# A change to a kernel

A Trainium2 kernel in raw Bass for eight cores. Each change is traced through the code before it is run; then its result is given, and at the end why.

## The inputs

From the reference program:

~~~python
D_MODEL = 1024
BATCH = 16
SEQ = 2048
DEPTH = 1
CHUNK = 64
Q_BLOCK = 128
N_MEM = 256
EPS = 1e-5
NEG_INF = -1e30
D_MIX = D_MODEL
MLA_HEADS = 8
MLA_NOPE = 64
MLA_ROPE = 32
MLA_V = 64
MLA_Q_RANK = 256
MLA_KV_RANK = 128
ROPE_THETA = 10000.0
SSD_HEADS = 8
SSD_HEADDIM = 64
SSD_INNER = SSD_HEADS * SSD_HEADDIM
SSD_GROUPS = 2
SSD_STATE = 128
SSD_CONV = 4
SSD_CONV_DIM = SSD_INNER + 2 * SSD_GROUPS * SSD_STATE
DT_MIN = 0.001
DT_MAX = 0.1
IN_COLS = MLA_Q_RANK + MLA_KV_RANK + MLA_ROPE + SSD_INNER + SSD_CONV_DIM + SSD_HEADS
XA_HEADS = 4
XA_HEAD_DIM = D_MODEL // XA_HEADS
N_EXPERT_GROUPS = 4
EXPERTS_PER_GROUP = 8
N_EXPERTS = N_EXPERT_GROUPS * EXPERTS_PER_GROUP
TOP_K = 2
D_EXPERT = 256
DEEPNORM_ALPHA = (2.0 * DEPTH) ** 0.25
DEEPNORM_BETA = (8.0 * DEPTH) ** -0.25
kernel_name = "hybrid_mla_ssd_hmoe_deepnorm"
def setup_inputs(seed: int = 0) -> dict:
    key = jax.random.key(seed)
    ks = jax.random.split(key, 40)
    L = DEPTH
    def nrm(k, shape, fan_in, scale=1.0):
        return jax.random.normal(k, shape, jnp.float32) * (scale * fan_in ** -0.5)
    def gain(k, n):
        return 1.0 + 0.02 * jax.random.normal(k, (L, n), jnp.float32)
    def small(k, shape):
        return 0.01 * jax.random.normal(k, shape, jnp.float32)
    dt0 = jnp.exp(jax.random.uniform(ks[9], (L, SSD_HEADS), jnp.float32,
                                     minval=math.log(DT_MIN), maxval=math.log(DT_MAX)))
    return {
        "x": jax.random.normal(ks[0], (BATCH, SEQ, D_MODEL), jnp.float32),
        "mem": jax.random.normal(ks[1], (BATCH, N_MEM, D_MODEL), jnp.float32),
        "w_in": nrm(ks[2], (L, D_MODEL, IN_COLS), D_MODEL),
        "mla_q_norm": gain(ks[3], MLA_Q_RANK),
        "w_q_up": nrm(ks[4], (L, MLA_Q_RANK, MLA_HEADS * (MLA_NOPE + MLA_ROPE)), MLA_Q_RANK),
        "mla_kv_norm": gain(ks[5], MLA_KV_RANK),
        "w_kv_up": nrm(ks[6], (L, MLA_KV_RANK, MLA_HEADS * (MLA_NOPE + MLA_V)), MLA_KV_RANK),
        "ssd_conv_w": nrm(ks[7], (L, SSD_CONV, SSD_CONV_DIM), SSD_CONV),
        "ssd_conv_b": small(ks[8], (L, SSD_CONV_DIM)),
        "ssd_dt_bias": dt0 + jnp.log(-jnp.expm1(-dt0)),
        "ssd_a_log": jnp.log(jax.random.uniform(ks[10], (L, SSD_HEADS), jnp.float32,
                                                minval=1.0, maxval=16.0)),
        "ssd_d": 1.0 + 0.1 * jax.random.normal(ks[11], (L, SSD_HEADS), jnp.float32),
        "ssd_norm": gain(ks[12], SSD_INNER),
        "w_out": nrm(ks[13], (L, D_MIX, D_MODEL), D_MIX, DEEPNORM_BETA),
        "ln1_g": gain(ks[14], D_MODEL),
        "ln1_b": small(ks[15], (L, D_MODEL)),
        "xa_wq": nrm(ks[16], (L, D_MODEL, D_MODEL), D_MODEL),
        "xa_wk": nrm(ks[17], (L, D_MODEL, D_MODEL), D_MODEL),
        "xa_wv": nrm(ks[18], (L, D_MODEL, D_MODEL), D_MODEL, DEEPNORM_BETA),
        "xa_wo": nrm(ks[19], (L, D_MODEL, D_MODEL), D_MODEL, DEEPNORM_BETA),
        "ln2_g": gain(ks[20], D_MODEL),
        "ln2_b": small(ks[21], (L, D_MODEL)),
        "router_group_w": nrm(ks[22], (L, D_MODEL, N_EXPERT_GROUPS), D_MODEL),
        "router_group_b": small(ks[23], (L, N_EXPERT_GROUPS)),
        "router_expert_w": nrm(ks[24], (L, D_MODEL, N_EXPERTS), D_MODEL),
        "router_expert_b": small(ks[25], (L, N_EXPERTS)),
        "expert_w_gate": nrm(ks[26], (L, N_EXPERTS, D_MODEL, D_EXPERT), D_MODEL),
        "expert_w_up": nrm(ks[27], (L, N_EXPERTS, D_MODEL, D_EXPERT), D_MODEL),
        "expert_w_down": nrm(ks[28], (L, N_EXPERTS, D_EXPERT, D_MODEL), D_EXPERT, DEEPNORM_BETA),
        "ln3_g": gain(ks[29], D_MODEL),
        "ln3_b": small(ks[30], (L, D_MODEL)),
    }
~~~

## The kernel

This version passes the check below. Parts that the changes do not touch are left out, as marked.

~~~python
import numpy as np
from contextlib import ExitStack
import concourse.bass as bass
import concourse.mybir as mybir
from concourse.bass_utils import run_bass_kernel_spmd
F32 = mybir.dt.float32
BF16 = mybir.dt.bfloat16
AF = mybir.ActivationFunctionType
ALU = mybir.AluOpType
N_CORES = 8
SEQ = 2048
D = 1024
NT = SEQ // 128
NG = SEQ // 512
ALPHA = 2.0 ** 0.25
EPS = 1e-5
NEXP = 32
class T:
    __slots__ = ("w", "r")
    def __init__(self):
        self.w = None
        self.r = {}
class Sched:
    def __init__(self, nc, es, n_dma=80):
        self.nc = nc
        self.eng = {"pe": nc.tensor, "act": nc.scalar, "dve": nc.vector, "pool": nc.gpsimd, "sp": nc.sync}
        self.sem = {k: es.enter_context(nc.semaphore("s_" + k)) for k in ("pe", "act", "dve", "pool")}
        self.cnt = {k: 0 for k in self.sem}
        self.dsem = [es.enter_context(nc.semaphore("d%d" % i)) for i in range(n_dma)]
        self.dcnt = [0] * n_dma
        n_cast = 16
        self.qslots = {"sp": list(range(0, (n_dma - n_cast) // 2)), "pool": list(range((n_dma - n_cast) // 2, n_dma - n_cast)),
                       "cast": list(range(n_dma - n_cast, n_dma))}
        self.qnext = {"sp": 0, "pool": 0, "cast": 0}
        self.seen = {}
        self.bregs = {}
    def _semof(self, key):
        return self.sem[key] if isinstance(key, str) else self.dsem[key]
    def _need(self, eng, reads, writes):
        need = {}
        def add(k, v):
            if k == eng:
                if eng == "pe":
                    return
                if self.cnt[eng] - v >= 4:
                    return
            if self.seen.get((eng, k), 0) >= v:
                return
            if need.get(k, 0) < v:
                need[k] = v
        for t in reads:
            if t.w is not None:
                add(*t.w)
        for t in writes:
            if t.w is not None:
                add(*t.w)
            for k, v in t.r.items():
                add(k, v)
        return need
    def _wait(self, eng, key, val):
        if self.seen.get((eng, key), 0) >= val:
            return
        self.eng[eng].wait_ge(self._semof(key), val)
        self.seen[(eng, key)] = val
    def _waits(self, eng, reads, writes):
        for k, v in self._need(eng, reads, writes).items():
            self._wait(eng, k, v)
# ... lines 68 to 75 left out
    def op(self, eng, reads, writes, emit):
        need = self._need(eng, reads, writes)
        keys = list(need)
        attach = keys[-1] if keys else None
        for k in keys[:-1]:
            self._wait(eng, k, need[k])
        r = emit()
        first, last = (r[0], r[-1]) if isinstance(r, list) else (r, r)
        if attach is not None:
            first._wait_ge(self._semof(attach), need[attach])
            self.seen[(eng, attach)] = need[attach]
        self.cnt[eng] += 1
        last.then_inc(self.sem[eng], 1)
        self._commit((eng, self.cnt[eng]), reads, writes)
    def dma(self, q, out, in_, reads=(), writes=(), out_off=None, in_off=None, bound=None, slots=None, cond=None):
        self._waits(q, reads, writes)
# ... lines 92 to 110 left out
    def barrier(self, engines=("pe", "act", "dve", "pool", "sp"), full=False):
        skip = () if full else set(self.qslots["cast"])
        for e in engines:
            for k in self.sem:
                if self.cnt[k] > 0:
                    self._wait(e, k, self.cnt[k])
# ... lines 117 to 119 left out
def v3(ap, b):
    return ap.rearrange("p (a b) -> p a b", b=b)
def build(n_seq=2, stop_after=None, dumps=()):
    nc = bass.Bass("TRN2", target_bir_lowering=False)
    def din(name, shape):
        return nc.dram_tensor(name, list(shape), F32, kind="ExternalInput").ap()
# ... lines 126 to 160 left out
    NTOK = n_seq * SEQ
    NTI = (2 * NTOK) // 128 + 31
# ... lines 163 to 171 left out
    YS = nc.dram_tensor("YS", [NTI * 128, D], BF16, kind="Internal").ap()
# ... lines 173 to 180 left out
    with es:
        S = Sched(nc, es)
        def sb(name, shape, dt):
            return es.enter_context(nc.sbuf_tensor(name, list(shape), dt))
        ident_bf = sb("ident_bf", [128, 128], BF16)
        ones_bf = sb("ones_bf", [128, 128], BF16)
        ones_f = sb("ones_f", [128, 128], F32)
        tri_f = sb("tri_f", [128, 128], F32)
# ... lines 189 to 200 left out
        dcol = sb("dcol_s", [128, 4], F32)
        ncol = sb("ncol_s", [128, 4], F32)
        rb = sb("rb_s", [128, 36], F32)
        rw = sb("rw_s", [128, 8 * 36], BF16)
        small = sb("small", [128, 512], F32)
# ... lines 206 to 222 left out
        tC = T()
        tLN = T()
        tSmall = T()
        A = sb("arenaA", [128, 16384], BF16)
        H = sb("arenaH", [128, 16384], F32)
        K = sb("arenaK", [128, 16384], BF16)
        W = sb("arenaW", [128, 24576], BF16)
        lnst = sb("lnst", [128, 64], F32)
        tLNS = [T() for _ in range(4)]
        lnstate = {"i": 0}
        PS = [es.enter_context(nc.psum_tensor("ps%d" % i, [128, 1024], F32)) for i in range(4)]
        PT_ = [T() for _ in range(8)]
        pstate = {"b": 0}
        class Bank:
            def __init__(self, ap, toks):
                self.ap = ap
                self.toks = toks
            @property
            def bf(self):
                return self.ap.bitcast(BF16)
        busy = set()
        def ps1(hold=False):
            b = pstate["b"]
            while b in busy:
                b = (b + 1) % 8
            pstate["b"] = (b + 1) % 8
            bk_ = Bank(PS[b // 2][:, (b % 2) * 512:(b % 2) * 512 + 512], [PT_[b]])
            bk_.idx = [b]
            if hold:
                busy.add(b)
            return bk_
        def ps2(hold=False):
# ... lines 255 to 265 left out
        def psrel(bk_):
            for b in bk_.idx:
                busy.discard(b)
        def Wf(lo, hi):
            return W[:, lo:hi].bitcast(F32)
# ... lines 271 to 274 left out
        def dump(name, ap, toks):
            if name in dump_d:
                S.dma("pool", out=dump_d[name], in_=ap, reads=toks)
# ... lines 278 to 305 left out
        def rstd_from(dst, src, scale, reads, writes, eps=EPS):
            S.op("act", reads, writes, lambda: nc.scalar.activation(out=dst, in_=src, func=AF.Ln, scale=scale, bias=eps))
            S.op("act", [], writes, lambda: nc.scalar.activation(out=dst, in_=dst, func=AF.Exp, scale=-0.5))
# ... lines 309 to 336 left out
        catT = v3(K[:, :], SEQ)
        hview = v3(H[:, :], D)
        tH2D = [T() for _ in range(GT)]
        for s in range(n_seq):
# ... lines 341 to 410 left out
            xsT = v3(Hb(4096, 8192), SEQ)
            BT = v3(Hb(8192, 10240), SEQ)
            CT = v3(Hb(10240, 12288), SEQ)
            cqT = v3(Hb(12288, 14336), SEQ)
            ckvT = Hb(14336, 15360)
            kpe = Hb(15360, 16384)
            tZ, tXs, tB, tCt, tCq, tCkv, tKpe = T(), T(), T(), T(), T(), T(), T()
# ... lines 418 to 426 left out
            for tg in range(NG):
                cols = slice(tg * 512, (tg + 1) * 512)
# ... lines 429 to 438 left out
                bk = ps1()
# ... lines 440 to 445 left out
                ba, bb = ps1(), ps1()
# ... lines 447 to 457 left out
            for c in range(8):
# ... lines 459 to 465 left out
                for tg in range(NG):
                    p_, a_ = pre[tg % 2], acc[tg % 2]
                    tp, ta = tPre[tg % 2], tAcc[tg % 2]
                    bx = ps1()
# ... lines 470 to 486 left out
            S.op("act", [tDt], [tDt], lambda: nc.scalar.activation(out=dt_tok[:], in_=dt_tok[:], func=AF.Ln, bias=1.0))
            if stop_after == "P2":
                dump("cqT", cqT[:, 0, :], [tCq])
                dump("ckvT", ckvT, [tCkv])
                dump("kpe", kpe, [tKpe])
                dump("zs", zs[:, 0, :], [tZ])
                dump("xsT", xsT[:, 0, :], [tXs])
                dump("BT", BT[:, 0, :], [tB])
                dump("dt", dt_tok[:], [tDt])
                break
            S.barrier(engines=("act", "dve", "pool", "sp"))
# ... lines 498 to 617 stand in the diff
                    homes = [(W, 20544, 24576), (W, 14592, 16448), (LNGB, 0, 2048), (LNBB, 0, 2048)]
                for nm_, sz in (("R", 2048), ("E", 1024), ("xdt", 512), ("B", 256), ("DEC", 1024), ("xdte", 512), ("c0", 256),
                                ("M0", 512), ("M1", 512), ("C0", 512), ("C1", 512), ("c1", 256)):
                    for n_, (t_, lo, hi) in enumerate(homes):
                        if hi - lo >= sz:
                            at[nm_] = t_[:, lo:lo + sz]
# ... lines 624 to 637 stand in the diff
            prev_f = Wf(9984, 11008)
            prev_bf = W[:, 11008:11520]
# ... lines 640 to 772 stand in the diff
            S.barrier(engines=("act", "dve", "pool", "sp"))
            wout = v3(W[:, 0:8192], 1024)
            tWoL = [T() for _ in range(8)]
            for k in range(8):
                S.dma("sp", out=wout[:, k, :], in_=DWB["wout"][k * 128:(k + 1) * 128, :], reads=[tDW["wout"][k]], writes=[tWoL[k]])
            load_ln(0)
            xres = [Wf(8192, 10240), Wf(10240, 12288)]
            hbW = [W[:, 12288:13312], W[:, 13312:14336]]
            tXr, tHb = [T(), T()], [T(), T()]
            tH = [T() for _ in range(NT)]
# ... lines 783 to 807 left out
            S.barrier(engines=("act", "dve", "pool", "sp"))
# ... lines 809 to 836 left out
            for c in range(8):
                b_ = ps1()
# ... lines 839 to 1018 left out
            S.barrier(engines=("act", "dve", "pool", "sp"))
        if stop_after is None:
# ... lines 1021 to 1103 left out
            def scoped(f):
                n0 = len(nc.m.functions[0].allocations)
                f()
                for a_ in nc.m.functions[0].allocations[n0:]:
                    if isinstance(a_, mybir.Register):
                        S.eng[ENG_OF[a_.engine]].free_register(bass.RegisterHandle(a_.name, a_.engine))
            ENG_OF = {mybir.EngineType.SP: "sp", mybir.EngineType.PE: "pe"}
            def moe_w(ti):
                S._waits("sp", [tTab], [])
                for r_, o_ in zip(r_sp, (0, 96, 192)):
                    nc.sync.reg_load(r_, tabI[0:1, o_ + ti:o_ + ti + 1])
                ev = nc.sync.snap(r_sp[0], min_val=0, max_val=(NEXP - 1) * 128)
                sv = nc.sync.snap(r_sp[1], min_val=0, max_val=(NB - 1) * 6144)
                cv = nc.sync.snap(r_sp[2], min_val=0, max_val=1)
                S.dma("sp", out=W[:, bass.ds(sv, 6144)], in_=WEB[bass.ds(ev, 128), :], writes=[tEw[ti % NB]], cond=cv)
# ... lines 1119 to 1122 left out
            def moe_x(ti):
                S.dma("pool", out=xg[ti % 4], in_=XB[:, :], in_off=xidx[:, ti:ti + 1], bound=NTOK - 1, reads=[tXi], writes=[tXg[ti % 4]])
# ... lines 1125 to 1136 left out
            def moe_TH(ti):
                i = ti % 2
                pb = ps1()
                S.op("pe", [tHd[i], tC], pb.toks, lambda: [nc.tensor.transpose(
                    pb.bf[:, k * 128:(k + 1) * 128], hdn[i][:, k * 128:(k + 1) * 128], ident_bf[:]) for k in range(2)])
                S.op("dve", pb.toks, [tHt_[i]], lambda: nc.vector.tensor_copy(out=hdT[i], in_=v3(pb.bf[:, 0:256], 128)))
            def moe_D(ti):
                i = ti % 2
                bd2 = ps2()
                S.op("pe", [tHt_[i], tEw[ti % NB]], bd2.toks, lambda: [nc.tensor.matmul(
                    bd2.ap[:, hf * 512:(hf + 1) * 512], hdT[i][:, fc, :], W[:, bass.ds(wslot[ti] + (4096 + fc * 1024 + hf * 512), 512)],
# ... lines 1148 to 1154 stand in the diff
            moe_reg(0)
            moe_TR(0)
            moe_TR(1)
            tmpP = v3(A[:, 0:GT * 128].bitcast(F32), 32)
            posf = A[:, GT * 128:GT * 128 + GT * 4].bitcast(F32)
            posI = mo_i[:, 0:GT * 2]
            pq = lambda f: S.op("dve", [tM, tRk, tP], [tP], f)
            npre = 8
            h2a = [A[:, i * 2048:(i + 1) * 2048].bitcast(F32) for i in range(npre)]
# ... lines 1164 to 1172 stand in the diff
                if ti + 2 < NTI:
                    moe_TR(ti + 2)
# ... lines 1175 to 1180 stand in the diff
                    pq(lambda: V_.reduce_sum(out=posf, in_=tmpP, axis=AXX_))
                    pq(lambda: V_.tensor_tensor(out=posI, in0=RK[:], in1=posf, op=ALU.subtract))
                    pq(lambda: V_.tensor_scalar_mul(out=G12[:], in0=G12[:], scalar1=1.0 / ALPHA))
                    for g in range(min(npre, (n_seq - 1) * NT)):
                        S.dma("sp", out=h2a[g], in_=H2D[g * 128:(g + 1) * 128, :], reads=[tP, tM, tH2D[g]], writes=[tH2[g], tP, tM])
            scoped(lambda: moe_D(NTI - 1))
            for g in range(npre, (n_seq - 1) * NT):
                S.dma("sp", out=h2w[g - npre], in_=H2D[g * 128:(g + 1) * 128, :], reads=[tH2D[g]], writes=[tH2[g]] + tEw)
            S.barrier(engines=("pool",))
            NYB = 8
# ... lines 1191 to 1200 left out
            def comb_prefetch(i):
                gt = order[i]
                for k in range(2):
                    S.dma("pool", out=ybuf[i % NYB][k], in_=YS[:, :], in_off=posI[:, gt * 2 + k:gt * 2 + k + 1], bound=NTI * 128 - 1,
                          reads=[tP], writes=[tYb[i % NYB][k]])
            def comb_gen(i):
                gt = order[i]
                hh, th = h2_of(gt), tH2[gt]
# ... lines 1209 to 1246 left out
        S.barrier(engines=("sp",), full=True)
# ... lines 1248 to 1280 left out
    dcol = np.stack([sd[pair * 2 + (np.arange(128) // 64)] for pair in range(4)], axis=1)
    ncol = g("ssd_norm").reshape(4, 128).T
# ... lines 1283 to 1316 left out
~~~

## The check

Each version is built for the chip and then run in the instruction-level simulator with its race detector on. The run must end, and the outputs must be finite and agree with the reference within bounds. A version can fail by a data race, a semaphore race, a deadlock, NaN or inf, wrong values, a read of memory that it has not written, or a refusal by the build. The simulator fills memory that was never written with NaN and refuses most reads of bytes that still belong to an earlier tile.

## Change 1, to the kernel above

~~~diff
--- before.py
+++ after.py
@@ -498,120 +498,108 @@
             qT = [A[:, i * 2048:(i + 1) * 2048] for i in range(2)]
             kT = [A[:, (2 + i) * 2048:(3 + i) * 2048] for i in range(2)]
             Vaug = [v3(A[:, (4 + i) * 2048:(5 + i) * 2048], 128) for i in range(2)]
-            PTb = [A[:, 12288 + i * 512:12288 + (i + 1) * 512] for i in range(3)]
+            NPT = 4
+            PTb = [A[:, 12288 + i * 512:12800 + i * 512] for i in range(3)] + [A[:, 15872:16384]]
             rdb = A[:, 13824:14848].bitcast(F32)
             t1 = [Wf(0, 1024), A[:, 14848:15872].bitcast(F32)]
             t2 = [Wf(1024, 2048), Wf(13568, 14592)]
-            tQ, tK, tV, tPT = [T(), T()], [T(), T()], [T(), T()], [T(), T(), T()]
+            tQ, tK, tV, tPT = [T(), T()], [T(), T()], [T(), T()], [T() for _ in range(NPT)]
             tT1, tT2, tRd = [T(), T()], [T(), T()], T()
             tCat = [T() for _ in range(8)]
             S.op("dve", [], [tV[0]], lambda: nc.vector.memset(Vaug[0][:, :, 64:128], 1.0))
             S.op("dve", [], [tV[1]], lambda: nc.vector.memset(Vaug[1][:, :, 0:64], 1.0))
             SCALE = 96.0 ** -0.5
-            pstate_pt = {"i": 0}
+            def bank():
+                while len(busy) == 8:
+                    yield
+                return ps1(hold=True)
             def qkv_head(h):
                 hp = h % 2
                 q_h, k_h, V_h = qT[hp], kT[hp], Vaug[hp]
                 tq, tk, tv = tQ[hp], tK[hp], tV[hp]
+                vo = 0 if hp == 0 else 64
                 for tg in range(NG):
                     cols = slice(tg * 512, (tg + 1) * 512)
-                    S.op("dve", [tKpe], [tk], lambda: nc.vector.tensor_copy(out=k_h[64:96, cols], in_=kpe[64:96, cols]))
-                    yield
                     tt1, tt2 = tT1[tg % 2], tT2[tg % 2]
                     u1, u2 = t1[tg % 2], t2[tg % 2]
-                    ba = ps1(hold=True)
+                    ba = yield from bank()
                     S.op("pe", [tWs, tCq], ba.toks, lambda: [nc.tensor.matmul(
                         ba.ap[0:96, :], wq_s[:, r, h * 96:(h + 1) * 96], cqT[:, r, cols], start=(r == 0), stop=(r == 1)) for r in range(2)])
                     yield
                     S.op("dve", ba.toks + [tC], [tt1], lambda: nc.vector.tensor_tensor(out=u1[0:96, :], in0=ba.ap[0:96, :], in1=cc[0:96, cols], op=ALU.mult))
                     psrel(ba)
-                    bb = ps1(hold=True)
+                    bb = yield from bank()
                     S.op("pe", [tWs, tCq], bb.toks, lambda: [nc.tensor.matmul(
                         bb.ap[0:96, :], wq_sw[:, r, h * 96:(h + 1) * 96], cqT[:, r, cols], start=(r == 0), stop=(r == 1)) for r in range(2)])
                     yield
                     S.op("dve", bb.toks + [tC], [tt2], lambda: nc.vector.tensor_tensor(out=u2[0:96, :], in0=bb.ap[0:96, :], in1=ss[0:96, cols], op=ALU.mult))
                     psrel(bb)
-                    bk = ps1(hold=True)
+                    bk = yield from bank()
                     S.op("pe", [tWs, tCkv], bk.toks, lambda: nc.tensor.matmul(
                         bk.ap[0:64, :], wkv_s[:, h * 128:h * 128 + 64], ckvT[:, cols], start=True, stop=True))
+                    yield
                     S.op("dve", [tt1, tt2], [tq], lambda: nc.vector.tensor_tensor(out=q_h[0:96, cols], in0=u1[0:96, :], in1=u2[0:96, :], op=ALU.add))
                     yield
                     S.op("dve", bk.toks, [tk], lambda: nc.vector.tensor_copy(out=k_h[0:64, cols], in_=bk.ap[0:64, :]))
                     psrel(bk)
+                    S.op("dve", [tKpe], [tk], lambda: nc.vector.tensor_copy(out=k_h[64:96, cols], in_=kpe[64:96, cols]))
                     yield
-                vo = 0 if hp == 0 else 64
-                for half in range(2):
-                    bv = ps1()
-                    S.op("pe", [tWs, tCkv], bv.toks, lambda: [nc.tensor.matmul(
-                        bv.ap[:, j * 64:(j + 1) * 64], ckvT[:, (half * 8 + j) * 128:(half * 8 + j + 1) * 128],
-                        wkv_s[:, h * 128 + 64:(h + 1) * 128], start=True, stop=True) for j in range(8)])
-                    S.op("dve", bv.toks, [tv], lambda: nc.vector.tensor_copy(out=V_h[:, half * 8:(half + 1) * 8, vo:vo + 64], in_=v3(bv.ap, 64)))
-                    yield
-            def attn_head(h):
+                    if tg % 2 == 1:
+                        half = tg // 2
+                        bv = yield from bank()
+                        S.op("pe", [tWs, tCkv], bv.toks, lambda: [nc.tensor.matmul(
+                            bv.ap[:, j * 64:(j + 1) * 64], ckvT[:, (half * 8 + j) * 128:(half * 8 + j + 1) * 128],
+                            wkv_s[:, h * 128 + 64:(h + 1) * 128], start=True, stop=True) for j in range(8)])
+                        yield
+                        S.op("dve", bv.toks, [tv], lambda: nc.vector.tensor_copy(out=V_h[:, half * 8:(half + 1) * 8, vo:vo + 64], in_=v3(bv.ap, 64)))
+                        psrel(bv)
+                        yield
+            items = [(h, g, kj) for h in range(8) for g in range(NG) for kj in range(4 * g + 4)]
+            sbank, obank = {}, {}
+            LOOK, LAG = 2, 2
+            def drain(bo, h, g):
+                orow = slice(0, 64) if h % 2 == 0 else slice(64, 128)
+                drow = slice(64, 128) if h % 2 == 0 else slice(0, 64)
+                S.op("act", bo.toks, [tRd], lambda: nc.scalar.activation(out=rdb[drow, :], in_=bo.ap[drow, :], func=AF.Ln))
+                yield
+                S.op("act", [tRd], [tRd], lambda: nc.scalar.activation(out=rdb[drow, :], in_=rdb[drow, :], func=AF.Exp, scale=-1.0))
+                yield
+                S.op("dve", bo.toks + [tRd], [tCat[h // 2]], lambda: nc.vector.tensor_tensor(
+                    out=catT[orow, h // 2, g * 512:(g + 1) * 512], in0=bo.ap[orow, :], in1=rdb[drow, :], op=ALU.mult))
+                psrel(bo)
+                yield
+            def emit_S(i):
+                h, g, kj = items[i]
                 hp = h % 2
-                q_h, k_h, V_h = qT[hp], kT[hp], Vaug[hp]
-                tq, tk, tv = tQ[hp], tK[hp], tV[hp]
-                orow = slice(0, 64) if hp == 0 else slice(64, 128)
-                drow = slice(64, 128) if hp == 0 else slice(0, 64)
-                items = [(g, kj) for g in range(NG) for kj in range(4 * g + 4)]
-                sbank = {}
-                bo_of = {}
-                def emit_S(i):
-                    g, kj = items[i]
-                    c0 = max(0, kj - 4 * g) * 128
-                    if g not in bo_of:
-                        bo_of[g] = ps1(hold=True)
-                    b_ = ps1(hold=True)
-                    sbank[i] = b_
-                    S.op("pe", [tq, tk], b_.toks, lambda: nc.tensor.matmul(
-                        b_.ap[:, c0:512], k_h[0:96, kj * 128:(kj + 1) * 128], q_h[0:96, g * 512 + c0:(g + 1) * 512], start=True, stop=True))
-                LOOK = 2
-                for i in range(min(LOOK, len(items))):
-                    emit_S(i)
-                for i, (g, kj) in enumerate(items):
-                    nk = 4 * g + 4
-                    c0 = max(0, kj - 4 * g) * 128
-                    b_ = sbank.pop(i)
-                    pt, tpt = PTb[pstate_pt["i"] % 3], tPT[pstate_pt["i"] % 3]
-                    pstate_pt["i"] += 1
-                    S.op("act", b_.toks, [tpt], lambda: nc.scalar.activation(out=pt[:, c0:512], in_=b_.ap[:, c0:512], func=AF.Exp, scale=SCALE))
-                    psrel(b_)
-                    if kj >= 4 * g:
-                        S.op("dve", [], [tpt], lambda: nc.vector.memset(pt[64:128, c0:c0 + 64], 0.0))
-                    if i + LOOK < len(items):
-                        emit_S(i + LOOK)
-                    bo = bo_of[g]
-                    S.op("pe", [tpt, tv], bo.toks, lambda: nc.tensor.matmul(
-                        bo.ap[:, c0:512], V_h[:, kj, :], pt[:, c0:512], start=(kj == 0), stop=(kj == nk - 1)))
-                    if kj == nk - 1:
-                        S.op("act", bo.toks, [tRd], lambda: nc.scalar.activation(out=rdb[drow, :], in_=bo.ap[drow, :], func=AF.Ln))
-                        S.op("act", [tRd], [tRd], lambda: nc.scalar.activation(out=rdb[drow, :], in_=rdb[drow, :], func=AF.Exp, scale=-1.0))
-                        S.op("dve", bo.toks + [tRd], [tCat[h // 2]], lambda: nc.vector.tensor_tensor(
-                            out=catT[orow, h // 2, g * 512:(g + 1) * 512], in0=bo.ap[orow, :], in1=rdb[drow, :], op=ALU.mult))
-                        psrel(bo)
-                    yield
-            def p4_gen():
-                for _ in qkv_head(0):
-                    pass
-                for h in range(8):
-                    nxt = qkv_head(h + 1) if h + 1 < 8 else None
-                    for n_, _ in enumerate(attn_head(h)):
-                        if nxt is not None and n_ % 2 == 1:
-                            if next(nxt, "done") == "done":
-                                nxt = None
-                        yield
-                    if nxt is not None:
-                        for _ in nxt:
-                            pass
-            if stop_after == "P4":
-                for _ in p4_gen():
-                    pass
-                dump("cat_attn", catT[:, 0:4, :], tCat)
-                break
+                c0 = max(0, kj - 4 * g) * 128
+                b_ = ps1(hold=True)
+                sbank[i] = b_
+                S.op("pe", [tQ[hp], tK[hp]], b_.toks, lambda: nc.tensor.matmul(
+                    b_.ap[:, c0:512], kT[hp][0:96, kj * 128:(kj + 1) * 128], qT[hp][0:96, g * 512 + c0:(g + 1) * 512], start=True, stop=True))
+            def emit_exp(i):
+                h, g, kj = items[i]
+                c0 = max(0, kj - 4 * g) * 128
+                b_ = sbank.pop(i)
+                pt, tpt = PTb[i % NPT], tPT[i % NPT]
+                S.op("act", b_.toks, [tpt], lambda: nc.scalar.activation(out=pt[:, c0:512], in_=b_.ap[:, c0:512], func=AF.Exp, scale=SCALE))
+                psrel(b_)
+                if kj >= 4 * g:
+                    S.op("dve", [], [tpt], lambda: nc.vector.memset(pt[64:128, c0:c0 + 64], 0.0))
+            def emit_PV(i, side):
+                h, g, kj = items[i]
+                hp = h % 2
+                c0 = max(0, kj - 4 * g) * 128
+                pt, tpt = PTb[i % NPT], tPT[i % NPT]
+                if kj == 0:
+                    obank[(h, g)] = ps1(hold=True)
+                bo = obank[(h, g)]
+                S.op("pe", [tpt, tV[hp]], bo.toks, lambda: nc.tensor.matmul(
+                    bo.ap[:, c0:512], Vaug[hp][:, kj, :], pt[:, c0:512], start=(kj == 0), stop=(kj == 4 * g + 3)))
+                if kj == 4 * g + 3:
+                    side.append(drain(obank.pop((h, g)), h, g))
             def ssd_set(i):
                 so = 16 if i == 0 else 64
                 at = {}
-                o = 2048
                 if i == 0:
                     homes = [(W, 2048, 9984)]
                 else:
@@ -624,14 +612,13 @@
                             homes[n_] = (t_, lo + sz, hi)
                             break
                 fl = lambda k: at[k].bitcast(F32)
-                d = dict(
+                return dict(
                     adt=small[:, so:so + 8], acs_sb=small[:, so + 8:so + 16], dte=small[:, so + 16:so + 24],
                     cdk=small[:, so + 24:so + 32], dd=small[:, so + 32:so + 40], nacs=small[:, so + 40:so + 48],
                     R=fl("R"), E=fl("E"), DEC=fl("DEC"), Mfin=[at["M0"], at["M1"]], CexpT=[at["C0"], at["C1"]],
                     xdt=at["xdt"], xdte=at["xdte"], Btok=at["B"], cbm=[fl("c0"), fl("c1")],
-                    tAdt=T(), tSm2=T(), tR=T(), tE=T(), tDec=T(), tXdt=T(), tXdte=T(), tBtok=T(), tCbm=T(),
+                    tAdt=T(), tSm2=T(), tR=[T(), T()], tE=T(), tDec=T(), tXdt=T(), tXdte=T(), tBtok=T(), tCbm=[T(), T()], tCdk=T(),
                     tMf=[T(), T()], tCe=[T(), T()])
-                return d
             LNGB = lng[:].bitcast(BF16)
             LNBB = lnb[:].bitcast(BF16)
             SB = [ssd_set(0), ssd_set(1)]
@@ -640,133 +627,213 @@
             yz = Wf(11520, 12544)
             sq = W[:, 12544:13056]
             rstd_g = Wf(13056, 13312)
-            yv = Wf(13312, 13568)
-            tPrevF, tPrevB, tYv, tYz, tSq2, tRg = T(), T(), T(), T(), T(), T()
+            yv = [Wf(13312, 13568), small[:, 112:240]]
+            tPrevF, tPrevB, tYv, tYz, tSq2, tRg = T(), T(), [T(), T()], [T(), T()], [T(), T()], T()
             S.op("dve", [], [tPrevF], lambda: nc.vector.memset(prev_f, 0.0))
             S.op("dve", [], [tPrevB], lambda: nc.vector.memset(prev_bf, 0.0))
             def ssd_stage1(c):
                 B_ = SB[c % 2]
                 adt, acs_sb, dte, cdk, dd, nacs = B_["adt"], B_["acs_sb"], B_["dte"], B_["cdk"], B_["dd"], B_["nacs"]
                 R, E, DEC, Mfin, CexpT, xdt, xdte, Btok, cbm = (B_[k] for k in ("R", "E", "DEC", "Mfin", "CexpT", "xdt", "xdte", "Btok", "cbm"))
-                tAdt, tSm2, tR, tE, tDec, tXdt, tXdte, tBtok, tCbm, tMf, tCe = (B_[k] for k in (
-                    "tAdt", "tSm2", "tR", "tE", "tDec", "tXdt", "tXdte", "tBtok", "tCbm", "tMf", "tCe"))
+                tAdt, tSm2, tR, tE, tDec, tXdt, tXdte, tBtok, tCbm, tMf, tCe, tCdk = (B_[k] for k in (
+                    "tAdt", "tSm2", "tR", "tE", "tDec", "tXdt", "tXdte", "tBtok", "tCbm", "tMf", "tCe", "tCdk"))
                 tsl = slice(c * 128, (c + 1) * 128)
                 dtc = dt_tok[:, c * 8:(c + 1) * 8]
+                bx = yield from bank()
                 S.op("dve", [tDt, tC], [tAdt], lambda: nc.vector.tensor_tensor(out=adt, in0=dtc, in1=a_bc[:], op=ALU.mult))
-                bx = ps1()
-                S.op("pe", [tXs, tC], bx.toks, lambda: [nc.tensor.transpose(
-                    bx.bf[:, j * 128:(j + 1) * 128], xsT[:, j, tsl], ident_bf[:]) for j in range(4)])
+                S.op("pe", [tXs, tB, tC], bx.toks, lambda: [nc.tensor.transpose(
+                    bx.bf[:, j * 128:(j + 1) * 128], (xsT[:, j, tsl] if j < 4 else BT[:, j - 4, tsl]), ident_bf[:]) for j in range(6)])
+                yield
                 S.op("dve", bx.toks + [tDt], [tXdt], lambda: nc.vector.tensor_tensor(
                     out=v3(xdt, 64), in0=v3(bx.bf[:, 0:512], 64), in1=dtc.unsqueeze(2).to_broadcast([128, 8, 64]), op=ALU.mult))
-                bb_ = ps1()
-                S.op("pe", [tB, tC], bb_.toks, lambda: [nc.tensor.transpose(
-                    bb_.bf[:, g * 128:(g + 1) * 128], BT[:, g, tsl], ident_bf[:]) for g in range(2)])
-                S.op("act", bb_.toks, [tBtok], lambda: nc.scalar.copy(out=Btok, in_=bb_.bf[:, 0:256]))
-                yield
-                ba_ = ps1()
-                S.op("pe", [tAdt, tC], ba_.toks, lambda: [
-                    nc.tensor.matmul(ba_.ap[:, 0:8], tri_f[:], adt, start=True, stop=True),
-                    nc.tensor.matmul(ba_.ap[:, 8:16], ones_f[:], adt, start=True, stop=True)])
-                S.op("act", ba_.toks, [tSm2], lambda: nc.scalar.copy(out=acs_sb, in_=ba_.ap[:, 0:8]))
-                S.op("dve", ba_.toks + [tSm2], [tSm2], lambda: nc.vector.tensor_tensor(out=dd, in0=ba_.ap[:, 8:16], in1=acs_sb, op=ALU.subtract))
-                S.op("act", [tSm2], [tSm2], lambda: nc.scalar.activation(out=dte, in_=dd, func=AF.Exp))
-                S.op("act", ba_.toks, [tSm2], lambda: nc.scalar.activation(out=cdk, in_=ba_.ap[:, 8:16], func=AF.Exp))
-                S.op("dve", [tSm2], [tSm2], lambda: nc.vector.tensor_scalar_mul(out=nacs, in0=acs_sb, scalar1=-1.0))
-                yield
-                S.op("dve", [tXdt, tSm2], [tXdte], lambda: nc.vector.tensor_tensor(
+                for g in range(2):
+                    S.op("dve", [tAdt, tC], [tR[g]], lambda: nc.vector.tensor_tensor(
+                        out=v3(R[:, g * 512:(g + 1) * 512], 128), in0=tri_f[:].unsqueeze(1).to_broadcast([128, 4, 128]),
+                        in1=adt[:, g * 4:(g + 1) * 4].unsqueeze(2).to_broadcast([128, 4, 128]), op=ALU.mult))
+                    yield
+                S.op("act", bx.toks, [tBtok], lambda: nc.scalar.copy(out=Btok, in_=bx.bf[:, 512:768]))
+                S.op("pe", [tAdt, tC], bx.toks, lambda: [
+                    nc.tensor.matmul(bx.ap[:, 0:8], tri_f[:], adt, start=True, stop=True),
+                    nc.tensor.matmul(bx.ap[:, 8:16], ones_f[:], adt, start=True, stop=True)])
+                yield
+                S.op("dve", bx.toks, [tSm2], lambda: nc.vector.tensor_copy(out=acs_sb, in_=bx.ap[:, 0:8]))
+                S.op("dve", [], [tSm2], lambda: nc.vector.tensor_scalar_mul(out=nacs, in0=bx.ap[:, 0:8], scalar1=-1.0))
+                S.op("dve", bx.toks, [tSm2], lambda: nc.vector.tensor_tensor(out=dd, in0=bx.ap[:, 8:16], in1=acs_sb, op=ALU.subtract))
+                bA = yield from bank()
+                S.op("pe", [tR[0], tC], bA.toks, lambda: nc.tensor.matmul(bA.ap, ones_f[:], R[:, 0:512], start=True, stop=True))
+                yield
+                S.op("act", [tSm2], [tCdk], lambda: nc.scalar.activation(out=dte, in_=dd, func=AF.Exp))
+                S.op("act", bx.toks, [tCdk], lambda: nc.scalar.activation(out=cdk, in_=bx.ap[:, 8:16], func=AF.Exp))
+                S.op("pe", [tB, tCt], bx.toks, lambda: [nc.tensor.matmul(
+                    bx.ap[:, 256 + g * 128:384 + g * 128], BT[:, g, tsl], CT[:, g, tsl], start=True, stop=True) for g in range(2)])
+                yield
+                S.op("dve", [tXdt, tCdk], [tXdte], lambda: nc.vector.tensor_tensor(
                     out=v3(xdte, 64), in0=v3(xdt, 64), in1=dte.unsqueeze(2).to_broadcast([128, 8, 64]), op=ALU.mult))
-                S.op("dve", [tAdt, tC], [tR], lambda: nc.vector.tensor_tensor(
-                    out=v3(R, 128), in0=tri_f[:].unsqueeze(1).to_broadcast([128, 8, 128]),
-                    in1=adt.unsqueeze(2).to_broadcast([128, 8, 128]), op=ALU.mult))
+                S.op("act", bx.toks, [tCbm[0]], lambda: nc.scalar.copy(out=cbm[0], in_=bx.ap[:, 256:384]))
+                S.op("act", bx.toks, [tCbm[1]], lambda: nc.scalar.copy(out=cbm[1], in_=bx.ap[:, 384:512]))
+                psrel(bx)
                 yield
                 for g in range(2):
-                    bc = ps1()
-                    S.op("pe", [tB, tCt], bc.toks, lambda: nc.tensor.matmul(bc.ap[:, 0:128], BT[:, g, tsl], CT[:, g, tsl], start=True, stop=True))
-                    S.op("act", bc.toks, [tCbm], lambda: nc.scalar.copy(out=cbm[g], in_=bc.ap[:, 0:128]))
-                    bA = ps1(hold=True)
-                    S.op("pe", [tR, tC], bA.toks, lambda: nc.tensor.matmul(bA.ap, ones_f[:], R[:, g * 512:(g + 1) * 512], start=True, stop=True))
-                    yield
-                    S.op("act", bA.toks, [tDec], lambda: nc.scalar.activation(out=DEC, in_=bA.ap, func=AF.Exp))
                     for hh in range(4):
-                        S.op("dve", bA.toks + [tC, tDec, tSm2], [tE], lambda: nc.vector.scalar_tensor_tensor(
+                        S.op("dve", bA.toks + [tC, tSm2], [tE], lambda: nc.vector.scalar_tensor_tensor(
                             out=E[:, hh * 128:(hh + 1) * 128], in0=bA.ap[:, hh * 128:(hh + 1) * 128],
                             scalar=nacs[:, g * 4 + hh:g * 4 + hh + 1], in1=negmask[:, 0:128], op0=ALU.add, op1=ALU.add))
+                        if hh % 2 == 1:
+                            yield
+                    S.op("act", bA.toks, [tDec], lambda: nc.scalar.activation(out=DEC, in_=bA.ap, func=AF.Exp))
+                    psrel(bA)
                     S.op("act", [tE], [tE], lambda: nc.scalar.activation(out=E, in_=E, func=AF.Exp))
-                    psrel(bA)
+                    if g == 0:
+                        bA = yield from bank()
+                        S.op("pe", [tR[1], tC], bA.toks, lambda: nc.tensor.matmul(bA.ap, ones_f[:], R[:, 512:1024], start=True, stop=True))
                     yield
-                    S.op("dve", [tE, tCbm], [tMf[g]], lambda: nc.vector.tensor_tensor(
-                        out=v3(Mfin[g], 128), in0=v3(E, 128), in1=cbm[g].unsqueeze(1).to_broadcast([128, 4, 128]), op=ALU.mult))
                     S.op("dve", [tDec, tCt], [tCe[g]], lambda: nc.vector.tensor_tensor(
                         out=v3(CexpT[g], 128), in0=v3(DEC, 128), in1=CT[:, g, tsl].unsqueeze(1).to_broadcast([128, 4, 128]), op=ALU.mult))
+                    yield
+                    S.op("dve", [tE, tCbm[g]], [tMf[g]], lambda: nc.vector.tensor_tensor(
+                        out=v3(Mfin[g], 128), in0=v3(E, 128), in1=cbm[g].unsqueeze(1).to_broadcast([128, 4, 128]), op=ALU.mult))
                     yield
             def ssd_stage2(c):
                 B_ = SB[c % 2]
                 cdk, Mfin, CexpT, xdt, xdte, Btok = (B_[k] for k in ("cdk", "Mfin", "CexpT", "xdt", "xdte", "Btok"))
-                tSm2, tXdt, tXdte, tBtok, tMf, tCe = (B_[k] for k in ("tSm2", "tXdt", "tXdte", "tBtok", "tMf", "tCe"))
+                tCdk, tXdt, tXdte, tBtok, tMf, tCe = (B_[k] for k in ("tCdk", "tXdt", "tXdte", "tBtok", "tMf", "tCe"))
                 tsl = slice(c * 128, (c + 1) * 128)
-                for pair in range(4):
-                    g = pair // 2
-                    by = ps1()
-                    for hp in range(2):
-                        h = pair * 2 + hp
-                        hh = h % 4
-                        rows = slice(hp * 64, hp * 64 + 64)
-                        tp_ = None if hp == 0 else (0, 64)
-                        S.op("pe", [tXdt, tMf[g], tPrevB, tCe[g]], by.toks, lambda: [
-                            nc.tensor.matmul(by.ap[rows, 0:128], xdt[:, h * 64:(h + 1) * 64], Mfin[g][:, hh * 128:(hh + 1) * 128],
-                                             start=True, stop=False, tile_position=tp_),
-                            nc.tensor.matmul(by.ap[rows, 0:128], prev_bf[:, h * 64:(h + 1) * 64], CexpT[g][:, hh * 128:(hh + 1) * 128],
-                                             start=False, stop=True, tile_position=tp_)])
-                    S.op("dve", by.toks + [tXs, tC], [tYv], lambda: nc.vector.scalar_tensor_tensor(
-                        out=yv, in0=xsT[:, pair, tsl], scalar=dcol[:, pair:pair + 1], in1=by.ap[:, 0:128], op0=ALU.mult, op1=ALU.add))
-                    S.op("dve", [tYv, tZ], [tYz], lambda: nc.vector.tensor_tensor(
-                        out=yz[:, pair * 128:(pair + 1) * 128], in0=yv, in1=zs[:, pair, tsl], op=ALU.mult))
-                    S.op("act", [tYz], [tSq2], lambda: nc.scalar.activation(
-                        out=sq[:, pair * 128:(pair + 1) * 128], in_=yz[:, pair * 128:(pair + 1) * 128], func=AF.Square))
-                    yield
-                    if pair % 2 == 1:
-                        bn_ = ps1()
-                        S.op("pe", [tSq2, tC], bn_.toks, lambda: [nc.tensor.matmul(
-                            bn_.ap[:, 0:128], ones_bf[:], sq[:, (pair - 1 + i) * 128:(pair + i) * 128], start=(i == 0), stop=(i == 1)) for i in range(2)])
-                        rstd_from(rstd_g, bn_.ap[:, 0:128], 1.0 / 256, bn_.toks, [tRg])
-                        for pp in (pair - 1, pair):
-                            S.op("dve", [tYz, tRg, tC], [tCat[4 + pp]], lambda: nc.vector.scalar_tensor_tensor(
-                                out=catT[:, 4 + pp, tsl], in0=yz[:, pp * 128:(pp + 1) * 128], scalar=ncol[:, pp:pp + 1], in1=rstd_g,
-                                op0=ALU.mult, op1=ALU.mult))
-                        yield
-                bst = ps1()
+                def mm_y(g, by):
+                    for pi in range(2):
+                        for hp in range(2):
+                            h = g * 4 + pi * 2 + hp
+                            hh = h % 4
+                            rows = slice(hp * 64, hp * 64 + 64)
+                            tp_ = None if hp == 0 else (0, 64)
+                            S.op("pe", [tXdt, tMf[g], tPrevB, tCe[g]], by.toks, lambda: [
+                                nc.tensor.matmul(by.ap[rows, pi * 128:(pi + 1) * 128], xdt[:, h * 64:(h + 1) * 64], Mfin[g][:, hh * 128:(hh + 1) * 128],
+                                                 start=True, stop=False, tile_position=tp_),
+                                nc.tensor.matmul(by.ap[rows, pi * 128:(pi + 1) * 128], prev_bf[:, h * 64:(h + 1) * 64], CexpT[g][:, hh * 128:(hh + 1) * 128],
+                                                 start=False, stop=True, tile_position=tp_)])
+                def skip(g, by, pi):
+                    pair = g * 2 + pi
+                    S.op("dve", by.toks + [tXs, tC], [tYv[pi]], lambda: nc.vector.scalar_tensor_tensor(
+                        out=yv[pi], in0=xsT[:, pair, tsl], scalar=dcol[:, pair:pair + 1], in1=by.ap[:, pi * 128:(pi + 1) * 128], op0=ALU.mult, op1=ALU.add))
+                def gate(g, pi):
+                    pair = g * 2 + pi
+                    S.op("dve", [tYv[pi], tZ], [tYz[g]], lambda: nc.vector.tensor_tensor(
+                        out=yz[:, pair * 128:(pair + 1) * 128], in0=yv[pi], in1=zs[:, pair, tsl], op=ALU.mult))
+                def square(g):
+                    S.op("act", [tYz[g]], [tSq2[g]], lambda: nc.scalar.activation(
+                        out=sq[:, g * 256:(g + 1) * 256], in_=yz[:, g * 256:(g + 1) * 256], func=AF.Square))
+                def ssum(g, by):
+                    S.op("pe", [tSq2[g], tC], by.toks, lambda: [nc.tensor.matmul(
+                        by.ap[:, 256:384], ones_bf[:], sq[:, (g * 2 + i) * 128:(g * 2 + i + 1) * 128], start=(i == 0), stop=(i == 1)) for i in range(2)])
+                def ln_(by):
+                    S.op("act", by.toks, [tRg], lambda: nc.scalar.activation(out=rstd_g, in_=by.ap[:, 256:384], func=AF.Ln, scale=1.0 / 256, bias=EPS))
+                    psrel(by)
+                def ex_():
+                    S.op("act", [tRg], [tRg], lambda: nc.scalar.activation(out=rstd_g, in_=rstd_g, func=AF.Exp, scale=-0.5))
+                def fin(g):
+                    for pp in (g * 2, g * 2 + 1):
+                        S.op("dve", [tYz[g], tRg, tC], [tCat[4 + pp]], lambda: nc.vector.scalar_tensor_tensor(
+                            out=catT[:, 4 + pp, tsl], in0=yz[:, pp * 128:(pp + 1) * 128], scalar=ncol[:, pp:pp + 1], in1=rstd_g,
+                            op0=ALU.mult, op1=ALU.mult))
+                b0 = yield from bank()
+                mm_y(0, b0)
+                yield
+                skip(0, b0, 0)
+                b1 = yield from bank()
+                mm_y(1, b1)
+                yield
+                skip(0, b0, 1)
+                yield
+                gate(0, 0)
+                gate(0, 1)
+                yield
+                square(0)
+                skip(1, b1, 0)
+                yield
+                ssum(0, b0)
+                skip(1, b1, 1)
+                yield
+                ln_(b0)
+                gate(1, 0)
+                gate(1, 1)
+                yield
+                ex_()
+                bst = yield from bank()
                 S.op("pe", [tBtok, tXdte], bst.toks, lambda: [nc.tensor.matmul(
                     bst.ap[:, g * 256:(g + 1) * 256], Btok[:, g * 128:(g + 1) * 128], xdte[:, g * 256:(g + 1) * 256],
                     start=True, stop=True) for g in range(2)])
-                S.op("dve", [tSm2], [tPrevF], lambda: nc.vector.tensor_tensor(
+                S.op("dve", [tCdk], [tPrevF], lambda: nc.vector.tensor_tensor(
                     out=v3(prev_f, 64), in0=v3(prev_f, 64), in1=cdk.unsqueeze(2).to_broadcast([128, 8, 64]), op=ALU.mult))
+                yield
+                square(1)
                 S.op("dve", bst.toks, [tPrevF], lambda: nc.vector.tensor_tensor(out=prev_f, in0=prev_f, in1=bst.ap, op=ALU.add))
+                psrel(bst)
+                yield
+                fin(0)
                 S.op("act", [tPrevF], [tPrevB], lambda: nc.scalar.copy(out=prev_bf, in_=prev_f))
-                yield
+                ssum(1, b1)
+                yield
+                ln_(b1)
+                yield
+                ex_()
+                yield
+                fin(1)
+                yield
+            def adv(gen):
+                return gen is not None and next(gen, "done") != "done"
             def p5_gen():
                 yield from ssd_stage1(0)
                 for c in range(NT):
-                    ga = ssd_stage1(c + 1) if c + 1 < NT else iter(())
+                    ga = ssd_stage1(c + 1) if c + 1 < NT else None
                     gb = ssd_stage2(c)
-                    a_alive = b_alive = True
-                    while a_alive or b_alive:
-                        if a_alive and next(ga, "done") == "done":
-                            a_alive = False
-                        if b_alive and next(gb, "done") == "done":
-                            b_alive = False
+                    while ga is not None or gb is not None:
+                        if not adv(gb):
+                            gb = None
+                        if not adv(ga):
+                            ga = None
                         yield
-            g4, g5 = p4_gen(), p5_gen()
-            alive = {"4": True, "5": True}
-            def step(gen, key, n):
-                for _ in range(n):
-                    if alive[key]:
-                        try:
-                            next(gen)
-                        except StopIteration:
-                            alive[key] = False
-            while alive["4"] or alive["5"]:
-                step(g4, "4", 2)
-                step(g5, "5", 1)
+            g5 = p5_gen()
+            nxt = qkv_head(0)
+            while nxt is not None:
+                if not adv(nxt):
+                    nxt = None
+                adv(g5)
+            side = []
+            NI = len(items)
+            per = NI // 8
+            def fill(i):
+                nonlocal_nxt = nx["q"]
+                if nonlocal_nxt is not None and i % per != 0 and not adv(nonlocal_nxt):
+                    nx["q"] = None
+                for d_ in list(side):
+                    if not adv(d_):
+                        side.remove(d_)
+                if not adv(g5):
+                    nx["5"] = False
+            nx = {"q": None, "5": True}
+            for i in range(-LOOK, NI + LAG):
+                if i >= 0 and i % per == 0 and i < NI and i // per + 1 < 8:
+                    nx["q"] = qkv_head(i // per + 1)
+                if i + LOOK < NI and (i + LOOK) % per == 0 and i >= 0:
+                    while nx["q"] is not None:
+                        if not adv(nx["q"]):
+                            nx["q"] = None
+                        else:
+                            for d_ in list(side):
+                                if not adv(d_):
+                                    side.remove(d_)
+                if 0 <= i < NI:
+                    emit_exp(i)
+                if i + LOOK < NI:
+                    while len(busy) == 8:
+                        fill(i)
+                    emit_S(i + LOOK)
+                if i >= LAG:
+                    while len(busy) == 8 and items[i - LAG][2] == 0:
+                        fill(i)
+                    emit_PV(i - LAG, side)
+                fill(i)
+            while side or nx["5"]:
+                fill(NI)
             if stop_after == "P5":
                 dump("cat_ssd", catT[:, 4:8, :], tCat)
                 break
@@ -1148,7 +1215,7 @@
                     start=(fc == 0), stop=(fc == 1)) for hf in range(2) for fc in range(2)])
                 yb, ty = Ysb[ti % 3], tY[ti % 3]
                 S.op("act", bd2.toks, [ty], lambda: nc.scalar.copy(out=yb, in_=bd2.ap))
-                S.dma("sp", out=YS[ti * 128:(ti + 1) * 128, :], in_=yb, reads=[ty])
+                S.dma("act", out=YS[ti * 128:(ti + 1) * 128, :], in_=yb, reads=[ty], slots="sp")
             for ti in range(3):
                 scoped(lambda: moe_w(ti))
                 moe_x(ti)
@@ -1164,9 +1231,6 @@
             h2w = [W[:, i * 2048:(i + 1) * 2048].bitcast(F32) for i in range(NT - npre)]
             tH2 = [T() for _ in range(GT)]
             for ti in range(NTI):
-                if ti + 3 < NTI:
-                    scoped(lambda: moe_w(ti + 3))
-                    moe_x(ti + 3)
                 if ti + 1 < NTI:
                     moe_reg(ti + 1)
                 scoped(lambda: moe_GU(ti))
@@ -1175,6 +1239,9 @@
                 if ti > 0:
                     scoped(lambda: moe_D(ti - 1))
                     nc.tensor.free_register(wslot[ti - 1].val)
+                if ti + 3 < NTI:
+                    scoped(lambda: moe_w(ti + 3))
+                    moe_x(ti + 3)
                 moe_TH(ti)
                 if ti == 4:
                     pq(lambda: V_.tensor_tensor(out=tmpP, in0=v3(ONE[:], 32), in1=Fv.unsqueeze(1).to_broadcast([128, GT * 2, 32]), op=ALU.mult))
~~~

### Trace

1. Hunks in order.
- Attention buffers: `PTb` grows to 4, the new one at `A[:, 15872:16384]`; `tPT` has 4 tokens; `bank()` holds a PSUM bank and yields while 8 are busy.
- `qkv_head`: `kpe` copy moved last; V half emitted at `tg % 2 == 1`, bank held.
- Attention flattened to 320 `items`, `LOOK, LAG = 2, 2`; `drain` becomes a side generator using `rdb`, `tRd`, `obank`.
- `ssd_set`: `tR`, `tCbm` split in two; new `tCdk`.
- `yv` doubled, second at `small[:, 112:240]`; `tYv`, `tYz`, `tSq2` split.
- `ssd_stage1`: one bank `bx` serves transposes, cumsums and CB; `nacs` now reads `bx`; `dte`, `cdk` under `tCdk`.
- `ssd_stage2`: two pairs per bank, sum of squares in columns 256:384, held banks.
- New driver loop with `fill`.
- MoE: `YS` store issued from `act` with `slots="sp"`; `moe_w`/`moe_x` moved after `moe_D`.

2. The scheduler's rule. `add` drops a same-engine need when `self.cnt[eng] - v >= 4` or for `pe`, and drops any need already in `seen`. `op` attaches the last need to the first instruction. In `op`, cross-engine order exists only through tokens passed in. `_commit` is left out (lines 68 to 75).

3. New buffers. `t1[1]` is `A[:, 14848:15872]`, so `PTb[3]` at 15872:16384 starts where it ends and finishes at the arena's 16384. `PTb[0..2]` end at 13824, the start of `rdb`. In `small`, set 1 has `so = 64` and ends at 64 + 48 = 112; `yv[1]` is 112:240, 128 fp32 like `Wf(13312, 13568)`. No SBUF tensor is added. Other users of `small[:, 112:240]` would stand in lines left out; barriers bracket the phase.

4. `PTb` rotation. At trip i: exp(i) writes slot i % 4, PV(i - 2) reads slot (i - 2) % 4. At i = 4, exp writes slot 0, last read by PV(0) at i = 2, recorded in `tPT[0].r`. exp(i + 2) overwrites slot (i - 2) % 4 two trips after its PV. Last trips: i = 320, 321 emit PV(318), PV(319) only. The rotation holds.

5. Is the next head's V written too early? `per = 40`. At i = 40, `qkv_head(2)` is created for parity 0, `fill` skips it (`i % per != 0` false). Head 0's PV(38) is at i = 40 and PV(39) at i = 41, before `fill(41)`. The write of `Vaug[0]` comes 6 or more yields later, under `tv`. Head 0's last S, item 39, was emitted at i = 37. At i = 38 the `(i + LOOK) % per == 0` loop finishes `qkv_head(1)` before `emit_S(40)`. For head 0 the opening loop finishes it before i = -2. Program order is right.

6. Bank count. Peak holds: S banks 2, `obank` 2 (a drain lasts 3 to 4 fills, next `kj == 0` follows at once), qkv 1, stage1 2 (`bx`, `bA`), stage2 2 (`b0`+`b1`, then `b1`+`bst`). Nine exceeds eight, so waits happen. Can a Python loop spin for ever? Drains advance in `fill` without needing banks and free one; stage2 holding `b0` and waiting on `b1` is the worst case, while stage1 releases `bx` only after getting `bA`. With S 2, obank 1, qkv 1, stage1 1, stage2 1 the count is 6, so a bank is free once a drain ends. In the forced-finish loop, `bank()` yields count as progress and advance `side`; without a drain the count is at most 2 + 1 + 2 + 2 = 7 besides qkv. No spin follows.

7. `rdb` sharing. Drains are at least 4 trips apart; each emits Ln, Exp, mult in 3 fills. The next Ln writes `tRd` and waits on the DVE reader. Ordered.

8. `bx` in stage1. PE transposes write bf columns 0:768 (fp32 0:384). DVE `xdt` reads, ACT copies `Btok`, both passing `bx.toks` as reads. The ACT read of columns 512:768 has no token wait on the DVE read unless `_commit` treats PSUM reads specially; the Trainium skill (PSUM — Partial Sum Buffer) states that ScalarE and VectorE reads of one bank and quadrant at once collide. In the earlier code the `dd` read and the `cdk` read were ordered through `tSm2`. Here `Btok` writes only `tBtok`. This is a read-read pair with no visible edge, unless the left-out `_commit` supplies one.

9. The `nacs` line. Sequence: PE cumsum writes `bx.ap[:, 0:16]` after the readers. DVE op a copies `acs_sb`, reads `bx.toks`, so its wait on `pe` is attached. DVE op b, `S.op("dve", [], [tSm2], ... in0=bx.ap[:, 0:8])`, lists no bank token. It writes `tSm2`, whose writer is op a with `cnt - v = 0`, so it waits on `s_dve` for op a, which followed the PE write. Read after write closes. The later PE write to 256:512 must wait on op b: op c reads `bx.toks` and is recorded; op c waits on op b through `tSm2`. PE waiting on op c covers op b. Closed.

10. `dd` and `cdk`. ACT `dte` reads `tSm2`, so it waits on DVE op c; ACT `cdk` then reads the bank after all three DVE reads. The CB matmul waits on both readers. ACT copies `cbm[0]`, `cbm[1]` wait on PE. `dte` overwrite at chunk c + 2 is under `tCdk`, read by `xdte` and `prev_f`. Ordered.

11. `bA`. Four DVE reads, then ACT `DEC` reads `bA` writing `tDec`. The earlier version forced DVE after ACT through `tDec` in the reads; that token is removed. ACT `DEC` needs PE and the previous `tDec` reader (`CexpT`), not the four DVE reads. So ACT and DVE may read the same bank together, unless `_commit` or `seen` happens to order them. The explicit `tDec` and `tSm2` edges in the passing code suggest the order was needed; the author's `[]` on op b suggests reads of bank tokens may be committed as exclusive. The deciding lines are left out.

12. Stage2 banks. `mm_y` finishes each start/stop group before the next `start=True`; clearing bits leaves data, and nothing accumulates afterwards. `ssum(0, b0)` writes 256:384 after both `skip` reads via tokens; `ln_` reads after PE. `rstd_g`: `fin(0)` is emitted before `ln_(b1)`, guarded by `tRg`. `yv[0]` is rewritten by `skip(1, b1, 0)` after `gate(0, 0)`. `prev_bf` is rewritten after both `mm_y`. Stage1(c + 2) starts only after stage2(c) ends. Transposed bf bytes later overwritten use `start=True`.

13. MoE. `act` is an HWDGE issuer; `S.dma` waits on `ty`, same engine with `cnt - v = 0`, so a wait is emitted. The slot logic is left out. Moving `moe_w(ti + 3)` after `moe_D(ti - 1)` adds readers to `tEw` before the write; `moe_reg(ti + 1)` does not use it.

14. Weighing. Data flow, indices and bank holds close. The one open item is the ACT/DVE read pairs on `bx` (step 8) and `bA` (step 11), with no printed edge; both are read-read, and any edge lies in unseen lines. No write-involving race is shown. The riskiest new write-related access is the untokened `nacs` read, closed by `[tSm2]`. The forecast is a pass, with a PSUM bank conflict as the main alternative.

Verdict before the run: it passes the check (chance of passing: 62 in 100).

### Result

The version failed with a data race.

~~~text
PsumBankConflict: PSUM bank conflict (core 0): DVE READ(ps3) and the earlier Activation READ(ps3) both use PSUM bank 6, partitions 0-31, and nothing orders them: the earlier instruction is Activation instruction #152 and engine DVE is only synchronized with Activation instructions through #151.
Prior Instruction I-1882 : ACT TensorCopy wait:S[s_pe]>=114 out=[dt.bfloat16@arenaW_set+5632:[[24576, 128], [1, 256]]] in=[dt.bfloat16@ps3_set+512:[[2048, 128], [1, 256]]]  update:S[s_act]++1
Current Instruction I-1876 : DVE TensorTensor wait:S[s_pe]>=114 out=[dt.bfloat16@arenaW_set+5120:[[24576, 128], [1, 512]]] in=[dt.bfloat16@ps3_set:[[2048, 128], [1, 512]], dt.float32@dt_tok_set:[[128, 128], [1, 8], [0, 64]]] op=AluOpType.mult  update:S[s_dve]++1
~~~

## Trying a fix

Step 8 found it: bank 6 of `ps3` is `bx`; ACT I-1882 is the `Btok` copy, DVE I-1876 the `xdt` multiply, both waiting only for `s_pe` at 114. `tXdt` and, for step 11's `bA` pair, `tE` supply the missing ACT-after-DVE edges.

~~~diff
--- before.py
+++ after.py
@@ -652,5 +652,5 @@
                         in1=adt[:, g * 4:(g + 1) * 4].unsqueeze(2).to_broadcast([128, 4, 128]), op=ALU.mult))
                     yield
-                S.op("act", bx.toks, [tBtok], lambda: nc.scalar.copy(out=Btok, in_=bx.bf[:, 512:768]))
+                S.op("act", bx.toks + [tXdt], [tBtok], lambda: nc.scalar.copy(out=Btok, in_=bx.bf[:, 512:768]))
                 S.op("pe", [tAdt, tC], bx.toks, lambda: [
                     nc.tensor.matmul(bx.ap[:, 0:8], tri_f[:], adt, start=True, stop=True),
@@ -681,5 +681,5 @@
                         if hh % 2 == 1:
                             yield
-                    S.op("act", bA.toks, [tDec], lambda: nc.scalar.activation(out=DEC, in_=bA.ap, func=AF.Exp))
+                    S.op("act", bA.toks + [tE], [tDec], lambda: nc.scalar.activation(out=DEC, in_=bA.ap, func=AF.Exp))
                     psrel(bA)
                     S.op("act", [tE], [tE], lambda: nc.scalar.activation(out=E, in_=E, func=AF.Exp))
~~~

Each ACT read now waits for the DVE write that follows from the last DVE read of its bank, and both producers are emitted earlier, so no cycle arises. Other shared reads pass through `tSm2`, `tRd` or a PE write. No space is added. The remaining risk is a fault hidden behind this one: other uses of `small[:, 112:240]`, or the left-out slot logic for the `YS` store from `act`. Chance of passing: 80 in 100.

The patched version failed with a data race.

~~~text
RaceCondition: Single-core race (core 0)
WRITE(arenaW) without proper synchronization with prior op READ(arenaW) which is DVE instruction #245, but this WRITE is only synchronized with DVE instructions through #241.
Prior Instruction I-2061 : DVE TensorTensor out=[dt.bfloat16@lng_set:[[2048, 128], [1, 512]]] in=[dt.float32@arenaW_set+11296:[[12288, 128], [1, 512]], dt.float32@arenaW_set+8064:[[12288, 128], [0, 4], [1, 128]]] op=AluOpType.mult  update:S[s_dve]++1
[cut]
~~~

### A second try, on top of the first

The first fault is gone; another shows. DVE #245 (I-2061) is `Mfin[0]` of set 1, reading `E` at 11296 and `cbm[0]` at 8064 (fp32). The WRITE line is cut; by recount it is likely DVE #250. After #245 in `fill(1)` come the memset of trip 2, `u1` of `qkv_head(1)` and two `fin(1)` ops (#246 to #249), then the g = 1 write of `E`. There `cnt - v` is 249 - 245 = 4, so `add` drops the `tE` need. Coverage through #241 fits `ln_(b1)` waiting on `fin(0)`. The change's interleaving exposed it. Distance orders nothing, so same-engine needs must stay, except on PE. One edit in `add` covers every such pair; another read on this write would be dropped too.

~~~diff
--- before.py
+++ after.py
@@ -42,6 +42,4 @@
             if k == eng:
                 if eng == "pe":
-                    return
-                if self.cnt[eng] - v >= 4:
                     return
             if self.seen.get((eng, k), 0) >= v:
~~~

The write of `E` now waits for `s_dve` to reach the `Mfin[0]` read, as does every same-engine reuse on ACT, DVE and Pool. Each added wait names an increment of an earlier instruction in the same queue, so it cannot close a cycle, and no space or semaphore is added. What remains is a fault hidden in later phases, above all the left-out DMA slot logic and other uses of `small`. Chance of passing: 80 in 100.

The patched version passed the check.

The passing run confirms both repairs together; the `tE` edge for `bA` was not tested alone, and the patched version was not run on a chip. Removing the distance rule mends every same-engine pair, but adds more order than the one reported pair needs and gives up the allowance for distant reuse. "Distance orders nothing, so same-engine needs must stay" goes too far in "must stay": the runs show only that this write, with four ops between and no wait that covers the reader, was refused. The message names the reader, but the writer rests on the recount. The Trainium skill (VectorE: DVE Perf Modes) reports that one intervening DVE op removed the same-engine stale reads that it measured, and nothing printed shows that this write after read, with four ops between, would harm a chip. For this pair the patch is shown only to satisfy the detector. The YS slot risk is a guess at left-out lines.

## Why change 1 failed

The deciding rule for the first fault is in the Trainium skill (PSUM — Partial Sum Buffer): two engines on one bank and quadrant at once collide, reads against reads included, at disjoint columns too. A chip would be harmed: the page reports status 1004 and wrong data for colliding readers when the reads overlap. In the earlier kernel the two reads used separate banks, `bx` and `bb_`.

The second fault is a write after a read on one engine. Instructions issued in between are not by themselves an order that the detector accepts at this gap; the write needs a wait that covers the reader, directly or through another engine. The earlier `add` had the same rule and passed, so what changed is which instructions and waits fall between reader and writer. The old g = 1 write of `E` read `tDec`, so it waited for the ACT write of `DEC`, which waited for the DVE read in `CexpT[0]`, emitted after `Mfin[0]`. That chain covered the reader, and the change removed `tDec` from the reads of the `E` write. The interleaving alone did not expose the fault.

The trace in hindsight. Step 8 found the first pair and the rule, then excused it: "unless the left-out `_commit` supplies one". Step 14 discounted it again: "both are read-read, and any edge lies in unseen lines". The skill page cited in step 8 counts read-read pairs as collisions. Waits are formed in the printed `_need`, whose read loop consults only `t.w`. The hand-placed `tDec` in the old `E` reads pointed to the need for such edges. `_commit` is left out, but `__slots__ = ("w", "r")` gives a token no mark that it is a PSUM bank, so the conflict was the outcome to forecast.

Step 11's `bA` pair had no token edge either and is likely a second conflict of this kind; the patched version orders it through `tE`.

Step 2 quoted `self.cnt[eng] - v >= 4`, but no step then counted the DVE instructions between a read and the reuse of its buffer under the new driver loop. The single `E` of each set, read by `Mfin` and rewritten for g = 1 after a yield, was the place to count. Step 11 saw that `tDec` was removed from the `E` reads, but weighed only the bank reads and not the reuse of `E` that the token also covered. Step 14's "No write-involving race is shown" rested on tokens whose needs that line may drop.

Step 6 holds: a generator that waits in `bank()` holds at most one other bank, so its count of 6 is a safe bound and no spin follows. Step 5's "6 or more yields" is true but loose: without bank waits, 11 yields come before the first `Vaug` write.

To carry over. When a change puts a ScalarE read and a VectorE read onto one PSUM bank, even at disjoint columns, find the wait between the two readers in the scheduler's dependency rule; a shared wait on the PE writer does not order them. When it also removes a token or changes how instructions interleave, recount every same-engine reuse that a distance rule lets through without a wait.
